# A change to a kernel

A Trainium2 kernel in Tile for eight cores. Each change is traced through the code before it is run; then its result is given, and at the end why.

## The inputs

From the reference program:

~~~python
D_MODEL = 1024
BATCH = 1
SEQ = 1024
DEPTH = 1
CTX_LEN = 256
GRID_W = 64
D_CONV = 1024
CONV_W = 3
N_Q_HEADS = 8
N_KV_HEADS = 2
HEAD_DIM = 128
GROUP = N_Q_HEADS // N_KV_HEADS
ROPE_THETA = 10000.0
D_FF = 2816
Q_BLOCK = 128
EPS = 1e-6
N_MOD = 9
Q_W = N_Q_HEADS * HEAD_DIM
KV_W = N_KV_HEADS * HEAD_DIM
PIECE_WIDTHS = (D_CONV, D_CONV, D_CONV, Q_W, KV_W, KV_W, 2 * D_MODEL)
D_IN = int(sum(PIECE_WIDTHS))
SPLITS = tuple(int(s) for s in np.cumsum(PIECE_WIDTHS)[:-1])
kernel_name = "hybrid_shortconv_gqa_macaron_dit_layer"
_drawn_inputs = setup_float32
def setup_float32(seed: int = 0) -> dict:
    key = jax.random.key(0)
    ks = jax.random.split(key, 24)
    def nrm(k, shape, scale):
        return jax.random.normal(k, shape, jnp.float32) * scale
    def gain(k, shape):
        return 1.0 + 0.1 * jax.random.normal(k, shape, jnp.float32)
    L = DEPTH
    return {
        "x": nrm(ks[0], (BATCH, SEQ, D_MODEL), 1.0),
        "c": nrm(ks[1], (BATCH, D_MODEL), 1.0),
        "ctx": nrm(ks[2], (BATCH, CTX_LEN, D_MODEL), 1.0),
        "c_ctx": nrm(ks[3], (D_MODEL,), 1.0),
        "w_mod": nrm(ks[4], (L, D_MODEL, N_MOD * D_MODEL), 0.5 * D_MODEL ** -0.5),
        "b_mod": nrm(ks[5], (L, N_MOD * D_MODEL), 0.02),
        "norm1_g": gain(ks[6], (L, D_MODEL)),
        "norm2_g": gain(ks[7], (L, D_MODEL)),
        "norm3_g": gain(ks[8], (L, D_MODEL)),
        "ffn1_w_in": nrm(ks[9], (L, D_MODEL, 2 * D_FF), D_MODEL ** -0.5),
        "ffn1_w_out": nrm(ks[10], (L, D_FF, D_MODEL), D_FF ** -0.5),
        "w_in": nrm(ks[11], (L, D_MODEL, D_IN), D_MODEL ** -0.5),
        "conv_w": nrm(ks[12], (L, CONV_W, D_CONV), CONV_W ** -0.5),
        "q_norm_g": gain(ks[13], (L, HEAD_DIM)),
        "k_norm_g": gain(ks[14], (L, HEAD_DIM)),
        "w_branch_conv": nrm(ks[15], (L, D_CONV, D_MODEL), D_CONV ** -0.5),
        "w_branch_attn": nrm(ks[16], (L, Q_W, D_MODEL), Q_W ** -0.5),
        "w_out": nrm(ks[17], (L, D_MODEL, D_MODEL), D_MODEL ** -0.5),
        "ffn2_w_in": nrm(ks[18], (L, D_MODEL, 2 * D_FF), D_MODEL ** -0.5),
        "ffn2_w_out": nrm(ks[19], (L, D_FF, D_MODEL), D_FF ** -0.5),
        "final_g": gain(ks[20], (D_MODEL,)),
    }
def setup_float32(seed=0):
    import zlib
    import numpy as np
    out = dict(_drawn_inputs(seed))
    spreads = {}
    factors = {'ctx': 8.0,
     'c_ctx': 5.192,
     'b_mod': 2.722,
     'norm1_g': 3.453,
     'norm3_g': 4.015,
     'q_norm_g': 8.0,
     'k_norm_g': 8.0}
    for name, (base, spread) in spreads.items():
        noise = np.random.default_rng([zlib.crc32(name.encode()), seed]).standard_normal(out[name].shape)
        drawn = base * np.exp(spread * noise) if base else spread * noise
        out[name] = __import__('jax').numpy.asarray(drawn.astype(out[name].dtype))
    for name, factor in factors.items():
        out[name] = (out[name] * factor).astype(out[name].dtype)
    return out
def setup_inputs():
    return {k: jnp.asarray(v).astype(jnp.bfloat16) for k, v in setup_float32(0).items()}
~~~

## The kernel

This version passes the check below. Parts that the changes do not touch are left out, as marked.

~~~python
from contextlib import ExitStack
import ml_dtypes
import numpy as np
from concourse import mybir, bass
from concourse.libnrt import (
    TRN2_NUM_CORES_PER_NODE,
    PhysicalAddress,
    get_dma_mask_from_physical,
    logical_to_physical_core_id,
)
from concourse.kernels.custom_comms.operand import DstId, remote_transfer
NODE = TRN2_NUM_CORES_PER_NODE
GR = [list(range(8))]
BF = mybir.dt.bfloat16
F32 = mybir.dt.float32
ACT = mybir.ActivationFunctionType
ALU = mybir.AluOpType
AX = mybir.AxisListType
T4 = ("core_a", "core_b")
P = 128
KD = 8
D = 1024
HID = 1408
NJ = 11
EPS = 1e-6
NT = 322
CH = ((130, 322), (0, 130))
KO = (0, 1, 2, 4, 3, 6, 5, 7)
LT = (194, 0)
HCH = ((0, 2), (2, 3), (5, 3), (8, 3))
def input_shard_spec():
    return {
        "ctx": (None, T4, None),
        "ffn1_w_out": (None, "hbm", None),
        "ffn2_w_out": (None, "hbm", None),
        "conv_w": (None, None, "hbm"),
        "w_out": (None, "hbm", None),
        "w_branch_conv": (None, None, "hbm"),
        "w_branch_attn": (None, None, "hbm"),
    }
def phys_of_rank(arm, r):
    lg = arm.logical - arm.logical % 8 + r
    return logical_to_physical_core_id(lg, arm.node_id_4, trn_type="TRN2")
def n_arms():
    same = all(
        logical_to_physical_core_id(l, 0, trn_type="TRN2")
        == logical_to_physical_core_id(l, 1, trn_type="TRN2")
        for l in range(NODE)
    )
    return NODE if same else 4 * NODE
def send(tc, cc, sem, plan, each, barrier_aps, wait_of=None):
    for arm in tc.SwitchCoreId([mybir.EngineType.Pool], n=n_arms()):
        me = arm.logical % 8
        taken, transfers = 0, []
        peers = []
        for r, dst, src in plan(me):
            pd = phys_of_rank(arm, r)
            peers.append((get_dma_mask_from_physical(arm.pa.phys, pd), PhysicalAddress.from_phys(pd), dst, src))
        for reach, pa, dst, src in sorted(peers, key=lambda v: v[0].bit_count()):
            free = reach & ~taken
            mine = [e for e in range(16) if free >> e & 1][:each]
            assert len(mine) == each
            mask = sum(1 << e for e in mine)
            taken |= mask
            transfers.append(
                remote_transfer(
                    dst_ids=[DstId(rid=pa.rid, pnc=pa.pnc)],
                    dma_engine_mask=mask,
                    remote_sem=sem.sem,
                    src=src,
                    dst=dst,
                )
            )
        if transfers:
            cc.remote_dma_fused(transfers)
        else:
            cc.wait_entry_barrier(synchronizes=barrier_aps)
        if wait_of is not None:
            n, acq = wait_of(me)
            if n:
                cc.wait_inc(sem, n, acquire=acq)
def exchange(tc, dst, src):
    with tc.collective(replica_groups=GR, alternate_barrier_sems=True, shared_outs=[dst], sems=1) as cc:
        send(tc, cc, cc.sems[0], lambda me: [(me ^ 1, dst, src)], 16, [dst])
        cc.wait_inc(cc.sems[0], 16, acquire=[dst])
def exchange_parts(tc, parts):
    with tc.collective(replica_groups=GR, alternate_barrier_sems=True, shared_outs=[d for d, _ in parts], sems=len(parts)) as cc:
        for sem, (dst, src) in zip(cc.sems, parts):
            send(tc, cc, sem, lambda me: [(me ^ 1, dst, src)], 16, [dst])
        for sem, (dst, src) in zip(cc.sems, parts):
            cc.wait_inc(sem, 16, acquire=[dst])
def gather16(tc, dst, src):
    with tc.collective(replica_groups=GR, alternate_barrier_sems=True, shared_outs=[dst], sems=1) as cc:
        inc = cc.remote_dma_broadcast_einops(dst, src, remote_sem=cc.sems[0], repeat="R p f -> S (R p) f")
        cc.wait_inc(cc.sems[0], inc, acquire=[dst])
def after(tc, inst, *on):
    for o in on:
        tc.add_manual_dep(
            inst.ins,
            o.ins.name,
            mybir.DependencyInfo(mybir.DependencyClass.Sync, mybir.DependencyReason.DATA),
            reason="weights behind an exchange",
        )
# ... lines 104 to 110 left out
        ax, half, f = d // 64, (d // 32) % 2, d % 32
# ... lines 112 to 119 left out
    ident = np.eye(128, dtype=np.float32)
# ... lines 121 to 124 left out
def kernel(tc, ins, outs):
# ... lines 126 to 134 left out
    ow = nc.sync.snap(1 - w)
    V, S_, G, Tn = nc.vector, nc.scalar, nc.gpsimd, nc.tensor
    E = mybir.EngineType
    with ExitStack() as top:
        pool = top.enter_context(tc.tile_pool(name="main", bufs=1))
        es = top.enter_context(ExitStack())
        pes = top.enter_context(ExitStack())
        dram = top.enter_context(tc.tile_pool(name="dram", bufs=1, space=bass.MemoryType.DRAM))
        g3d = dram.tile([1, D], F32, name="g3d")
        early = es.enter_context(tc.tile_pool(name="early", bufs=1))
        pp = pes.enter_context(tc.tile_pool(name="psum", bufs=8, space=bass.MemoryType.PSUM))
        top.enter_context(tc.manual_schedule(engines={E.PE, E.Activation, E.DVE, E.SP}))
        def ps(dt=F32):
            return pp.tile([P, 512] if dt == F32 else [P, 1024], dt, name="ps", tag="ps")
        def preload(name):
            S_.preload_act_table_set(name)
        LNEXP, EXPT, SILU = "natural_log_exp_and_others", "exp_and_others", "silu_and_others"
        vecc = early.tile([16, P], BF, name="vecc")
        vec = early.tile([80, P], BF, name="vec")
        vec2 = early.tile([30, P], BF, name="vec2")
        idb = pool.tile([P, 2, P], BF, name="idb")
        S_.dma_start(out=idb[:], in_=ident_d[:])
        S_.dma_start(out=vecc[0:8], in_=ins["c"][:].rearrange("o (k p) -> (o k) p", p=P))
        S_.dma_start(out=vecc[8:16], in_=ins["c_ctx"][:].rearrange("(k p) -> k p", p=P))
        S_.dma_start(out=vec[0:72], in_=ins["b_mod"][:].rearrange("o (k p) -> (o k) p", p=P))
        S_.dma_start(out=vec[72:80], in_=ins["norm1_g"][:].rearrange("o (k p) -> (o k) p", p=P))
        G.dma_start(out=vec2[0:8], in_=ins["norm2_g"][:].rearrange("o (k p) -> (o k) p", p=P))
        G.dma_start(out=vec2[8:16], in_=ins["norm3_g"][:].rearrange("o (k p) -> (o k) p", p=P))
        G.dma_start(out=vec2[16:28], in_=ins["conv_w"][0].rearrange("j (k p) -> (j k) p", p=P))
        G.dma_start(out=vec2[28:29], in_=ins["q_norm_g"][:, :])
        G.dma_start(out=vec2[29:30], in_=ins["k_norm_g"][:, :])
        ident, swap = idb[:, 0], idb[:, 1]
        ones = pool.tile([P, P], BF, name="ones")
        V.memset(ones[:], 1.0 / D)
        ones_h = pool.tile([P, P], BF, name="ones_h")
        V.memset(ones_h[:], 1.0 / 128)
        epst = pool.tile([P, 1], F32, name="epst")
        V.memset(epst[:], EPS)
        st = pool.tile([P, 3], F32, name="st")
        V.memset(st[:], 1.0)
        warm = pool.tile([P, 256], BF, name="warm")
        V.memset(warm[:], 0.0)
        def warm_up(n):
            for _ in range(n):
                Tn.matmul(wps[:, 0:256], warm[:, 0:P], warm[:], start=True, stop=True)
        wps = ps()
        warm_up(17)
        wm1 = early.tile([P, KD, 256], BF, name="wm1")
        nc.sync.dma_start(out=wm1[:], in_=ins["w_mod"][0][:, bass.ds(pid * 256, 256)].rearrange("(k p) c -> p k c", p=P))
        xl = [pool.tile([P, D], BF, name=f"xl{i}", tag=f"tmp{i}") for i in range(2)]
        xc = pool.tile([66, D], BF, name="xc", tag="tmp2")
# ... lines 186 to 190 left out
        def load_ffn_in(name, n, ci, gate=(), gate_b=(), throttle=False):
            j0, nj = HCH[ci]
            wt = pool.tile([P, 2, KD, nj * P], BF, name=f"{n}_{ci}", tag=f"ffn_in_{ci}")
            for ab in range(2):
                d = nc.sync.dma_start(
                    out=wt[:, ab],
                    in_=ins[name][0][:, bass.ds(w * HID + (ab * 2 * HID + j0 * P), nj * P)].rearrange("(k p) c -> p k c", p=P),
                )
                after(tc, d, *(gate if ab == 0 else gate_b or gate))
                if throttle:
                    if len(chain) >= 2:
                        after(tc, d, chain[-2])
                    chain.append(d)
            return wt
        chain = []
        def load_ffn_out(name, n, gate=(), throttle=False):
            tiles = []
            for i, (j0, nj) in enumerate(((0, 6), (6, 5))):
                wt = pool.tile([P, nj, D], BF, name=f"{n}_{i}", tag=f"ffn_out_{i}")
                for a, b in ((0, 3), (3, nj)):
                    d = nc.sync.dma_start(
                        out=wt[:, a:b], in_=ins[name][0][(j0 + a) * P : (j0 + b) * P, :].rearrange("(k p) c -> p k c", p=P)
                    )
                    after(tc, d, *gate)
                    if throttle:
                        after(tc, d, chain[-2])
                        chain.append(d)
                tiles.append(wt)
            return lambda i: tiles[0][:, i] if i < 6 else tiles[1][:, i - 6]
        vT = pool.tile([P, 126], F32, name="vT")
# ... lines 221 to 223 left out
        V.tensor_copy(out=vT[:, 0:16], in_=pv[:, 0:16])
        sc = pool.tile([P, KD, 2], BF, name="sc")
        ce = pool.tile([P, 16], F32, name="ce")
# ... lines 227 to 238 left out
        modT = pool.tile([P, 72, 2], F32, name="modT")
        row = early.tile([2, 256], F32, name="row1")
        rows = early.tile([16, 256], F32, name="rows1")
        row2 = early.tile([14, P], F32, name="row2")
        rows2 = early.tile([112, P], F32, name="rows2")
        col2 = early.tile([P, 7, 2], F32, name="col2")
        identf = pool.tile([P, P], F32, name="identf")
        xT = pool.tile([P, KD, NT], F32, name="xT")
        hT = pool.tile([P, KD, NT], BF, name="hT")
        sq = [pool.tile([P, KD, b - a], BF, name=f"sq{c}") for c, (a, b) in enumerate(CH)]
        def x_in(src, rows_, off):
            pt = ps(BF)
            for k in range(KD):
                Tn.transpose(pt[:, k * P : k * P + rows_], src[0:rows_, k * P : (k + 1) * P], ident[0:rows_, 0:rows_])
            V.tensor_copy(out=xT[:, :, off : off + rows_], in_=pt[:].rearrange("p (k n) -> p k n", n=P)[:, :, 0:rows_])
        def mod_finish(rows_, nblk, first):
            pt = ps()
            for j in range(nblk):
                Tn.transpose(pt[:, j * 16 : (j + 1) * 16], rows_[:, j * P : (j + 1) * P], identf[0:16, 0:16])
            V.tensor_add(
                out=modT[:, first : first + 8 * nblk].rearrange("p (r j) e -> p j r e", j=nblk),
                in0=pt[:, 0 : nblk * 16].rearrange("p (j r e) -> p j r e", j=nblk, e=2),
                in1=bT[:, first : first + 8 * nblk].rearrange("p (r j) -> p j r", j=nblk).unsqueeze(3).to_broadcast([P, nblk, 8, 2]),
            )
        SRC = ((xl[0], P, 194, "snd0"), (xl[1], P, 0, "snd1"), (xc, 66, 128, "rcv0"))
        xs = [pool.tile([r, D], BF, name=f"xs{i}", tag=tg) for i, (_, r, _, tg) in enumerate(SRC)]
        pm = ps()
# ... lines 266 to 269 left out
        V.tensor_copy(out=vT[:, 16:96], in_=pv[:, 0:80])
# ... lines 271 to 276 left out
        f1 = [load_ffn_in("ffn1_w_in", "f1", 0, gate_b=(row_ready,))]
        for ci in range(1, 4):
            f1.append(load_ffn_in("ffn1_w_in", "f1", ci))
        wm2 = early.tile([P, KD, 896], BF, name="wm2")
        nc.sync.dma_start(out=wm2[:], in_=ins["w_mod"][0][:, bass.ds(2048 + pid * 896, 896)].rearrange("(k p) c -> p k c", p=P))
        f1o = load_ffn_out("ffn1_w_out", "f1o")
        tab = pool.tile([P, 2, 256], F32, name="tab")
        nc.sync.dma_start(out=tab[:], in_=tab_d[bass.ds(t, 1)].rearrange("o p c n -> p (o c) n"))
        hmask = pool.tile([P, 2], F32, name="hmask")
        nc.sync.dma_start(out=hmask[:], in_=mask_d[bass.ds(t, 1)].rearrange("o p c -> p (o c)"))
        rstd = pool.tile([P, NT], F32, name="rstd")
        def rstd_of(mean_sq, dst):
            S_.activation(dst, mean_sq, ACT.Ln, bias=epst[:])
            S_.activation(dst, dst, ACT.Exp, scale=-0.5)
        def col_sums(pm, o, c, n):
            for k in range(KD):
                Tn.matmul(pm[:, o : o + n], ones[:], sq[c][:, k, 0:n], start=k == 0, stop=k == KD - 1)
        rstd_of(st[:], st[:])
        preload(SILU)
        V.tensor_copy(out=identf[:], in_=ident)
        hp = [ps(BF) for _ in range(4)]
        def xhat(lo, hi):
            for h in range(4):
                ks = slice(2 * h, 2 * h + 2)
                V.tensor_mul(out=hT[:, ks, lo:hi], in0=xT[:, ks, lo:hi], in1=rstd[:, lo:hi].unsqueeze(1).to_broadcast([P, 2, hi - lo]))
        def affine(a, b, parts, on_act=(0, 1, 4, 6)):
            for k in KO:
                for lo, hi, e in parts:
                    if k in on_act:
                        S_.activation(hT[:, k, lo:hi], hT[:, k, lo:hi], ACT.Identity, scale=a[:, k, e : e + 1], bias=b[:, k, e : e + 1])
                    else:
                        V.tensor_scalar(hT[:, k, lo:hi], hT[:, k, lo:hi], a[:, k, e : e + 1], b[:, k, e : e + 1], ALU.mult, ALU.add)
        def mod_ab(sh, scl, gi):
            a = pool.tile([P, KD, 2], F32, name=f"modA{sh}")
            V.scalar_tensor_tensor(
                a[:], modT[:, scl * 8 : scl * 8 + 8], 1.0, gT[gi].unsqueeze(2).to_broadcast([P, KD, 2]), ALU.add, ALU.mult
            )
            return a, modT[:, sh * 8 : sh * 8 + 8]
        for i, (src, r, off, _) in enumerate(SRC):
            V.tensor_scalar(xs[i][:], src[:], st[0:r, i : i + 1], None, ALU.mult)
        for i, (src, r, off, _) in enumerate(SRC):
            if i == 2:
                mod_finish(rows, 2, 0)
                a1, b1 = mod_ab(0, 1, 0)
            for k in range(KD):
                o = (k % 2) * 512 + off
                Tn.transpose(hp[k // 2][:, o : o + r], xs[i][:, k * P : (k + 1) * P], ident[0:r, 0:r])
        for k in range(KD):
            for lo, hi, e in ((0, NT, 0), (130, 194, 1)):
                src = hp[k // 2][:, (k % 2) * 512 + lo : (k % 2) * 512 + hi]
                if k not in (2, 3, 7):
                    V.tensor_scalar(hT[:, k, lo:hi], src, a1[:, k, e : e + 1], b1[:, k, e : e + 1], ALU.mult, ALU.add)
                else:
                    S_.activation(hT[:, k, lo:hi], src, ACT.Identity, scale=a1[:, k, e : e + 1], bias=b1[:, k, e : e + 1])
        h1 = pool.tile([P, NJ, NT], BF, name="h1")
        def ffn_in(tiles, lo, hi, hook=None):
            n = hi - lo
            jj = 0
            for ci, (j0, nj) in enumerate(HCH):
                for j in range(nj):
                    if 2 * n <= 512:
                        pa = ps()
                        A, B = pa[:, 0:n], pa[:, n : 2 * n]
                    else:
                        pa, pb = ps(), ps()
                        A, B = pa[:, 0:n], pb[:, 0:n]
                    for ab, dst in enumerate((A, B)):
                        for i, k in enumerate(KO):
                            Tn.matmul(dst, tiles[ci][:, ab, k, j * P : (j + 1) * P], hT[:, k, lo:hi], start=i == 0, stop=i == KD - 1)
                    sl = pool.tile([P, NT], BF, name="sl", tag="sl", bufs=2)
                    S_.activation(sl[:, 0:n], A, ACT.Silu)
                    V.tensor_mul(out=h1[:, j0 + j, lo:hi], in0=sl[:, 0:n], in1=B)
                    jj += 1
                    if hook:
                        hook(jj)
        def mod2(jj):
            if jj <= 3:
                x_in(*SRC[jj - 1][0:3])
            if jj == 5:
                pv = ps(BF)
                Tn.transpose(pv[:, 0:30], vec2[:], ident[0:30, 0:30])
                V.tensor_copy(out=vT[:, 96:126], in_=pv[:, 0:30])
            if jj == 7:
                pm = ps()
                for j in range(7):
                    for k in range(KD):
                        Tn.matmul(pm[:, 2 * j : 2 * j + 2], wm2[:, k, j * P : j * P + P], sc[:, k], start=k == 0, stop=k == KD - 1)
                V.tensor_copy(out=col2[:].rearrange("p j e -> p (j e)"), in_=pm[:, 0:14])
            if jj == 8:
                pm = ps()
                Tn.transpose(pm[0:14, 0:P], col2[:].rearrange("p j e -> p (j e)"), identf[:])
                V.tensor_copy(out=row2[:], in_=pm[0:14, 0:P])
                gather16(tc, rows2[:], row2[:])
        ffn_in(f1, 0, NT, mod2)
        snd = [pool.tile([P, KD, b - a], BF, name=f"snd{c}") for c, (a, b) in enumerate(CH)]
        rcv = [pool.tile([P, KD, b - a], BF, name=f"rcv{c}") for c, (a, b) in enumerate(CH)]
        PARTS = (((130, 194, 1), (194, 322, 0)), ((0, 130, 0),))
        def f1o_mm(c, d):
            a, b = CH[c]
            pm = ps()
            for i in range(NJ):
                Tn.matmul(pm[:, 0 : b - a], f1o(i)[:, d * P : (d + 1) * P], h1[:, i, a:b], start=i == 0, stop=i == NJ - 1)
            return pm
        def f1o_out(c, d, pm, act):
            a = CH[c][0]
            for lo, hi, e in PARTS[c]:
                dst, g = snd[c][:, d, lo - a : hi - a], gate1[:, d, e : e + 1]
                if act:
                    S_.activation(dst, pm[:, lo - a : hi - a], ACT.Copy, scale=g)
                else:
                    V.tensor_scalar(dst, pm[:, lo - a : hi - a], g, None, ALU.mult)
        def x1_own(c):
            a, b = CH[c]
            V.tensor_add(out=xT[:, :, a:b], in0=xT[:, :, a:b], in1=snd[c][:])
        pt = ps()
# ... lines 392 to 396 left out
        gate1 = pool.tile([P, KD, 2], F32, name="gate1")
# ... lines 398 to 403 left out
        gate2 = pool.tile([P, KD, 1], F32, name="gate2")
# ... lines 405 to 407 left out
        gqk = pool.tile([P, 2], F32, name="gqk")
        V.tensor_scalar(gqk[:, 0:1], vT[:, 124:125], 128.0 ** -0.5, None, ALU.mult)
        V.tensor_copy(out=gqk[:, 1:2], in_=vT[:, 125:126])
        diag = pool.tile([P, 12, P], BF, name="diag")
# ... lines 412 to 417 left out
        mid = es.enter_context(tc.tile_pool(name="mid", bufs=1, reuse_waits="tile"))
        wb = mid.tile([P, 2, KD, 512], BF, name="wb", tag="wb")
        wo = mid.tile([P, 4, D], BF, name="wo", tag="wo")
        win = ExitStack()
        wpool = win.enter_context(tc.tile_pool(name="win", bufs=1, reuse_waits="tile"))
        wi = {}
        def load_wi(nme, segs, where=wpool, tag=None, shape=None, gate=()):
            tot = sum(g[1] for g in segs)
            wt = where.tile([P, KD, tot], BF, name=f"wi_{nme}", tag=tag or f"wi_{nme}")
            o = 0
            for base, ln in segs:
                d = nc.sync.dma_start(
                    out=wt[:, :, o : o + ln], in_=ins["w_in"][0][:, bass.ds(w * ln + base, ln)].rearrange("(k p) c -> p k c", p=P)
                )
                after(tc, d, *gate)
                o += ln
            wi[nme] = wt
# ... lines 435 to 438 left out
        def x1_add(c):
            a, b = CH[c]
            for h in range(2):
                ks = slice(4 * h, 4 * h + 4)
                r = V.tensor_add(out=xT[:, ks, a:b], in0=xT[:, ks, a:b], in1=rcv[c][:, ks])
                S_.activation(sq[c][:, ks], xT[:, ks, a:b], ACT.Square)
            return r
        def norm2(c):
            a, b = CH[c]
            pm = ps()
            col_sums(pm, 0, c, b - a)
            rstd_of(pm[:, 0 : b - a], rstd[:, a:b])
        def norm2_apply(c):
            xhat(*CH[c])
            affine(a2, b2, PARTS[c])
# ... lines 454 to 463 left out
        f2 = []
        qT = pool.tile([P, 4, 256], BF, name="qT", tag="yf1")
        msg = pool.tile([P, 640], BF, name="msg")
        kvr = pool.tile([P, 4, 640], BF, name="kvr")
        uw = pool.tile([P, 4, 258], BF, name="uw")
        bg = pool.tile([P, 4, 256], BF, name="bg", tag="yf0")
        gt = pool.tile([P, 8, 256], BF, name="gt")
        h = hT
        def rope_norm(pq, nh, n, tok, gcol, dst, ctx_n=0):
            tot = ctx_n + nh * n
            qg = pool.tile([P, 512], BF, name="qg", tag="qg", bufs=2)
            S_.activation(qg[:, 0:tot], pq[:, 0:tot], ACT.Copy, scale=gqk[:, gcol : gcol + 1])
            qs = pool.tile([P, 512], BF, name="qs", tag="qs", bufs=2)
            S_.activation(qs[:, 0:tot], pq[:, 0:tot], ACT.Square)
            def rest():
# ... lines 479 to 482 left out
                r = pool.tile([P, 512], F32, name="rq", tag="tmp2")
# ... lines 484 to 486 left out
                t1 = pool.tile([P, 512], F32, name="t1", tag="tmp0")
                t2 = pool.tile([P, 512], F32, name="t2", tag="tmp1")
# ... lines 489 to 495 left out
            return rest
        def kv_part(c, behind=lambda: None):
            a = CH[c][0]
            cn, lt = (64, LT[c]) if c == 0 else (0, LT[c])
# ... lines 500 to 513 left out
        def conv_in(c, ct):
# ... lines 515 to 521 left out
            cgs = pool.tile([P, 130], BF, name="cgs", tag="cgs", bufs=2)
            S_.copy(out=cgs[:, 0:m], in_=pc[:, 130 : 130 + m])
            V.tensor_mul(out=uw[:, ct, 1 + c * P : 1 + c * P + P], in0=cgs[:, 0:P], in1=pc[:, 260 : 260 + P])
            if c == 1:
                hl = pool.tile([P, 2], F32, name="hl", tag="hl", bufs=2)
# ... lines 527 to 529 left out
        def q_part(c):
            lt = LT[c]
            pq = ps()
            for hh in range(4):
                for k in range(KD):
                    Tn.matmul(pq[:, hh * P : hh * P + P], wi["q"][:, k, hh * P : hh * P + P], h[:, k, lt : lt + P], start=k == 0, stop=k == KD - 1)
            return rope_norm(pq, 4, P, c * P, 0, qT[:, :, c * P : c * P + P])
# ... lines 537 to 540 left out
        def load_wb(i, nme, gate=()):
            for lo, src in ((0, w), (4, ow)):
                d = nc.sync.dma_start(out=wb[:, i, lo : lo + 4], in_=ins[nme][0][bass.ds(src * 512, 512), :].rearrange("(k p) c -> p k c", p=P))
                after(tc, d, *gate)
# ... lines 545 to 556 left out
        with tc.collective(replica_groups=GR, alternate_barrier_sems=True, shared_outs=[kvr[:]], sems=1) as cc:
            send(tc, cc, cc.sems[0], lambda me: [(2 * tt + me % 2, kvr[:, me // 2], msg[:]) for tt in range(4)], 4, [kvr[:]])
            cc.wait_inc(cc.sems[0], 16, acquire=[kvr[:]])
        rq0 = q_part(0)
        conv_in(0, 1)
# ... lines 562 to 566 left out
        late = es.enter_context(tc.tile_pool(name="late", bufs=1, reuse_waits="tile"))
        yown = late.tile([P, 4, 256], BF, name="yown")
        yoth = late.tile([P, 4, 256], BF, name="yoth")
        aps = ExitStack()
        pes.close()
        pS = aps.enter_context(tc.tile_pool(name="psS", bufs=2, space=bass.MemoryType.PSUM, reuse_waits="tile"))
        pF = aps.enter_context(tc.tile_pool(name="psF", bufs=2, space=bass.MemoryType.PSUM, reuse_waits="tile"))
        def psf(dt=F32):
            return pF.tile([P, 512] if dt == F32 else [P, 1024], dt, name="pf", tag="pf")
        vtx = late.tile([P, 4, 64], BF, name="vtx")
        vcx = late.tile([P, 2, P], BF, name="vcx")
        G.tensor_copy(out=vtx[:], in_=kvr[:, :, 576:640])
        oown = [late.tile([P, 4, P], BF, name=f"oown{c}") for c in range(2)]
        ooth = [late.tile([P, 4, P], BF, name=f"ooth{c}") for c in range(2)]
        m1 = [late.tile([P, 4, P], F32, name=f"m1{c}") for c in range(2)]
        mm = [late.tile([P, 4, P], BF, name=f"mm{c}") for c in range(2)]
        v4 = lambda ap: ap.rearrange("p (k n) -> p k n", k=4)
        def scores(u):
            c, hh = divmod(u, 4)
            q = qT[:, hh, c * P : c * P + P]
            s = pS.tile([P, 1536], F32, name="s", tag="s")
            Tn.matmul(s[:, 0:512], q, kvr[:, 0:2, 0:256], start=True, stop=True)
            Tn.matmul(s[:, 512:1024], q, kvr[:, 2:4, 0:256], start=True, stop=True)
            Tn.matmul(s[:, 1024:1280], q, kvr[:, 0:4, 256:320], start=True, stop=True)
            return s
        def row_max(s):
            mx = late.tile([P, 1], F32, name="mx", tag="mx", bufs=3)
            V.tensor_reduce(mx[:], s[:, 0:1280], AX.X, ALU.max, negate=True)
            return s, mx
        def soft(s, mx):
            pb = late.tile([P, 1280], BF, name="pb", tag="pb", bufs=3)
            sm = late.tile([P, 1], F32, name="sm", tag="sm", bufs=3)
            S_.activation(pb[:], s[:, 0:1280], ACT.Exp, bias=mx[:], accum_out=sm[:])
            return pb, sm
        def normalize(pb, sm):
            V.reciprocal(sm[:], sm[:])
            for a in (0, 640):
                V.tensor_scalar(pb[:, a : a + 640], pb[:, a : a + 640], sm[:], None, ALU.mult)
        def p_transpose(pb, banks=None):
            pT = late.tile([P, 10, P], BF, name="pT", tag="pT", bufs=2)
            ev = []
            for g in range(2):
                pt = banks[:, g * 512 : g * 512 + 512].bitcast(BF) if banks is not None else psf(BF)[:]
                for i in range(5):
                    Tn.transpose(pt[:, i * P : i * P + P], pb[:, (g * 5 + i) * P : (g * 5 + i + 1) * P], ident)
                ev.append((pT[:, g * 5 : g * 5 + 5].rearrange("p a b -> p (a b)"), pt[:, 0:640]))
            for dst, src in ev:
                S_.copy(out=dst, in_=src)
            return pT
        def p_v(u, pT, po=None):
            c, hh = divmod(u, 4)
            po = psf()[:] if po is None else po
            for i in range(10):
                vt = kvr[:, i // 2, 320 + (i % 2) * P : 448 + (i % 2) * P] if i < 8 else vcx[:, i - 8]
                Tn.matmul(po[:, 0:P], vt, pT[:, i], start=i == 0, stop=i == 9)
            S_.copy(out=oown[c][:, hh], in_=po[:, 0:P])
        def gate_part(c, i, cts=range(4), tanh=True):
# ... lines 624 to 631 left out
            if not tanh:
                z = pool.tile([P, n, P], F32, name="z", tag="tmp0")
# ... lines 634 to 641 left out
        def gate_tanh():
            late_tanh.pop()()
        def branch(c, i, alloc, cts=range(4), mid=None):
            cs = slice(c * P, c * P + P)
            py = alloc()
            n = len(cts)
            ks = slice(cts[0], cts[0] + n)
            for o, ct in enumerate(cts):
                if mid and o == 2:
                    mid()
                for j in range(KD):
                    if i == 0:
                        src = yown[:, j, cs] if j < 4 else yoth[:, j - 4, cs]
                    else:
                        src = oown[c][:, j] if j < 4 else ooth[c][:, j - 4]
                    Tn.matmul(py[:, o * P : o * P + P], wb[:, i, j, ct * P : ct * P + P], src, start=j == 0, stop=j == KD - 1)
            gts = gt[:, i * 4 + cts[0] : i * 4 + cts[0] + n, cs]
            if i == 0:
                V.scalar_tensor_tensor(m1[c][:, ks], gts, 1.0, v4(py[:, 0:512])[:, 0:n], ALU.add, ALU.mult)
            else:
                m2 = pool.tile([P, 4, P], F32, name="m2", tag="tmp2")
                V.scalar_tensor_tensor(m2[:], gts, 1.0, v4(py[:, 0:512]), ALU.add, ALU.mult)
                return V.tensor_add(out=mm[c][:], in0=m1[c][:], in1=m2[:])
        x2s = [s[:].rearrange("p k n -> p (k n)")[:, 0 : KD * P].rearrange("p (k n) -> p k n", k=KD) for s in snd]
        x2r = [s[:].rearrange("p k n -> p (k n)")[:, 0 : KD * P].rearrange("p (k n) -> p k n", k=KD) for s in rcv]
        def w_out_part(c, pms):
            for hf, pm in enumerate(pms):
                ks = slice(4 * hf, 4 * hf + 4)
                for o in range(4):
                    dd = 4 * hf + o
                    for i in range(4):
                        Tn.matmul(pm[:, o * P : o * P + P], wo[:, i, dd * P : dd * P + P], mm[c][:, i], start=i == 0, stop=i == 3)
                V.tensor_mul(out=x2s[c][:, ks], in0=v4(pm[:, 0:512]), in1=gate2[:, ks].to_broadcast([P, 4, P]))
            exchange_parts(tc, [(x2r[c][:, ks], x2s[c][:, ks]) for ks in (slice(0, 4), slice(4, 8))])
        def x2_own(c):
            V.tensor_add(out=xT[:, :, LT[c] : LT[c] + P], in0=xT[:, :, LT[c] : LT[c] + P], in1=x2s[c])
        def x2_add(c):
            lt = LT[c]
            for hf in range(2):
                ks = slice(4 * hf, 4 * hf + 4)
                r = V.tensor_add(out=xT[:, ks, lt : lt + P], in0=xT[:, ks, lt : lt + P], in1=x2r[c][:, ks])
                S_.activation(sq[c][:, ks, 0:P], xT[:, ks, lt : lt + P], ACT.Square)
            return r
        def norm3(c, alloc):
            lt = LT[c]
            pm = alloc()
            col_sums(pm, 0, c, P)
            rstd_of(pm[:, 0:P], rstd[:, lt : lt + P])
            xhat(lt, lt + P)
            affine(a3, b3, ((lt, lt + P, 0),))
# ... lines 692 to 697 left out
        def conv(cp):
            py = psf()
            for i in range(2):
                ct = 2 * cp + i
                for j in range(3):
                    Tn.matmul(py[:, i * 256 : i * 256 + 256], diag[:, j * 4 + ct], uw[:, ct, j : j + 256], start=j == 0, stop=j == 2)
            V.tensor_mul(out=yown[:, 2 * cp : 2 * cp + 2], in0=bg[:, 2 * cp : 2 * cp + 2], in1=py[:].rearrange("p (a n) -> p a n", a=2))
        def v_ctx():
            pt = psf(BF)
            for i in range(2):
                Tn.transpose(pt[:, i * P : i * P + P], vtx[:, 2 * i : 2 * i + 2].rearrange("p a b -> p (a b)"), ident)
            V.tensor_copy(out=vcx[:].rearrange("p a b -> p (a b)"), in_=pt[:, 0:256])
# ... lines 710 to 713 left out
        y_got = late.tile([P, 1], BF, name="y_got")
# ... lines 715 to 727 left out
        for u in range(6):
# ... lines 729 to 738 left out
            if u == 3:
                exchange(tc, ooth[0][:], oown[0][:])
            p0, p1, s2 = p1, p2, s3
        pss = lambda: pS.tile([P, 1536], F32, name="s", tag="s")
        pT6 = p_transpose(p0[0], pss())
        p_v(5, pT)
        preload(LNEXP)
        normalize(*p1)
        w_out_part(0, (pss(), psf()))
# ... lines 748 to 751 left out
        p_v(7, pT7)
        exchange(tc, ooth[1][:], oown[1][:])
        x2_add(0)
        branch(1, 0, pss, mid=lambda: norm3(0, psf))
        preload(SILU)
        gate_tanh()
        o_got = late.tile([P, 1], BF, name="o_got")
        o_mark = G.tensor_copy(out=o_got[:], in_=ooth[1][:, 0, 0:1])
        f2.append(load_ffn_in("ffn2_w_in", "f2", 3, gate=(o_mark,), throttle=True))
        f2o = load_ffn_out("ffn2_w_out", "f2o", throttle=True)
        fgb = pool.tile([P, D], BF, name="fgb", tag="tmp3")
        nc.sync.dma_start(out=fgb[:], in_=ins["final_g"][:].unsqueeze(0).to_broadcast([P, D]))
        g3row = [pool.tile([P, 512], F32, name=f"g3row{i}", tag=f"tmp{i}") for i in range(2)]
        fs = [[late.tile([P, 512], BF, name=f"fs{c}{hf}") for hf in range(2)] for c in range(2)]
        for hf in range(2):
            hs = slice(hf * 512, hf * 512 + 512)
            nc.sync.dma_start(out=g3row[hf][:], in_=g3d[:, hs].to_broadcast([P, 512]))
            nc.sync.dma_start(out=fs[1][hf][:], in_=ins["b_mod"][:, 8 * D + hf * 512 : 8 * D + hf * 512 + 512].to_broadcast([P, 512]))
        aps.close()
        pp = es.enter_context(tc.tile_pool(name="psum2", bufs=8, space=bass.MemoryType.PSUM, reuse_waits="tile"))
        x2tok = mid.tile([P, 2, D], F32, name="x2tok", tag="wo")
        gat = mid.tile([P, 2, 3, D], BF, name="gat", tag="wb")
        G.memset(gat[:], 0.0)
        res = [late.tile([P, D], BF, name=f"res{c}") for c in range(2)]
        junk = pool.tile([P, D], BF, name="junk", tag="tmp2")
        x2h = pool.tile([P, KD, P], BF, name="x2h", tag="yf0")
        x2l = pool.tile([P, KD, P], BF, name="x2l", tag="yf1")
        def x2_split(c):
            x2 = xT[:, :, LT[c] : LT[c] + P]
            S_.copy(out=x2h[:], in_=x2)
            V.tensor_sub(out=x2l[:], in0=x2, in1=x2h[:])
        def x2_rows(c):
            for hf in range(2):
                pt = ps()
                for k in range(4):
                    for i, src in enumerate((x2h, x2l)):
                        Tn.matmul(pt[:, k * P : k * P + P], src[:, hf * 4 + k], ident, start=i == 0, stop=i == 1)
                S_.copy(out=x2tok[:, c, hf * 512 : hf * 512 + 512], in_=pt[:])
        fr = [[late.tile([P, 512], BF, name=f"fr{c}{hf}") for hf in range(2)] for c in range(2)]
        def ffn2_out(c):
            lt = LT[c]
            for hf in range(2):
                hs = slice(hf * 512, hf * 512 + 512)
                pm = ps()
                for i in range(NJ):
                    Tn.matmul(pm[:], h1[:, i, lt : lt + P], f2o(i)[:, hs], start=i == 0, stop=i == NJ - 1)
                V.scalar_tensor_tensor(fs[c][hf][:], pm[:], 0.5, g3row[hf][:], ALU.mult, ALU.mult)
                exchange(tc, fr[c][hf][:], fs[c][hf][:])
                V.tensor_add(out=x2tok[:, c, hs], in0=x2tok[:, c, hs], in1=fs[c][hf][:])
        yf_of = {}
        new_yf = lambda: [pool.tile([P, 512], F32, name=f"yf{i}", tag=f"yf{i}") for i in range(2)]
        ss = [late.tile([P, 3], F32, name=f"ss{c}") for c in range(2)]
        def finish(c):
            yf = yf_of[0] if c else yf_of.setdefault(0, new_yf())
            for hf in range(2):
                hs = slice(hf * 512, hf * 512 + 512)
                V.tensor_add(out=x2tok[:, c, hs], in0=x2tok[:, c, hs], in1=fr[c][hf][:])
                S_.activation(junk[:, hs], x2tok[:, c, hs], ACT.Square, scale=1.0 / 32, accum_out=ss[c][:, hf : hf + 1])
                V.tensor_mul(out=yf[hf][:], in0=x2tok[:, c, hs], in1=fgb[:, hs])
            V.tensor_add(out=ss[c][:, 2:3], in0=ss[c][:, 0:1], in1=ss[c][:, 1:2])
            rstd_of(ss[c][:, 2:3], ss[c][:, 2:3])
            V.tensor_scalar(res[c][:, 0:512], yf[0][:], ss[c][:, 2:3], None, ALU.mult)
            S_.activation(res[c][:, 640:1024], yf[1][:, 128:512], ACT.Copy, scale=ss[c][:, 2:3])
            V.tensor_scalar(res[c][:, 512:640], yf[1][:, 0:128], ss[c][:, 2:3], None, ALU.mult)
            with tc.collective(replica_groups=GR, alternate_barrier_sems=True, shared_outs=[gat[:, c]], sems=1) as cc:
                def plan(me):
                    if me < 2:
                        return []
                    rs = slice(64 * (me % 2), 64 * (me % 2) + 64)
                    return [(0, gat[rs, c, me // 2 - 1], res[c][rs])]
                send(tc, cc, cc.sems[0], plan, 8, [gat[:, c]], wait_of=lambda me: (48 if me == 0 else 0, [gat[:, c]]))
            nc.sync.dma_start(out=out[0][c * P : c * P + P, :], in_=res[c][:])
            nc.sync.dma_start(out=out[0].rearrange("(t c p) d -> c p t d", t=4, c=2)[c][:, 1:4], in_=gat[:, c])
        def hook(jj):
            if jj == 2:
                branch(1, 1, ps)
            if jj == 4:
                w_out_part(1, (ps(), ps()))
                x2_own(1)
            if jj == 5:
                x2_split(0)
            if jj == 10:
                x2_rows(0)
            if jj == 9:
                x2_add(1)
        ffn_in(f2, LT[0], LT[0] + P, hook)
        preload(LNEXP)
        norm3(1, ps)
        preload(SILU)
        for hf in range(2):
            V.tensor_add(out=g3row[hf][:], in0=g3row[hf][:], in1=fs[1][hf][:])
        ffn2_out(0)
        def hook2(jj):
            if jj == 1:
                x2_split(1)
            if jj == 5:
                x2_rows(1)
            if jj == 6:
                preload(LNEXP)
                finish(0)
                preload(SILU)
        ffn_in(f2, LT[1], LT[1] + P, hook2)
        preload(LNEXP)
        ffn2_out(1)
        finish(1)
~~~

## The check

Each version is built for the chip and then run in the instruction-level simulator with its race detector on. The run must end, and the outputs must be finite and agree with the reference within bounds. A version can fail by a data race, a semaphore race, a deadlock, NaN or inf, wrong values, a read of memory that it has not written, or a refusal by the build. The simulator fills memory that was never written with NaN and refuses most reads of bytes that still belong to an earlier tile. Tile gives a tile its slot at its first write; tiles of one tag take their slots in the order in which the code first writes them, while other ready work may be reordered; a deadlock over slots is found when the kernel is built.

## Change 1, to the kernel above

~~~diff
--- before.py
+++ after.py
@@ -32,7 +32,7 @@
     return {
         "ctx": (None, T4, None),
         "ffn1_w_out": (None, "hbm", None),
-        "ffn2_w_out": (None, "hbm", None),
+        "ffn2_w_out": (None, None, "hbm"),
         "conv_w": (None, None, "hbm"),
         "w_out": (None, "hbm", None),
         "w_branch_conv": (None, None, "hbm"),
@@ -329,7 +329,7 @@
                 else:
                     S_.activation(hT[:, k, lo:hi], src, ACT.Identity, scale=a1[:, k, e : e + 1], bias=b1[:, k, e : e + 1])
         h1 = pool.tile([P, NJ, NT], BF, name="h1")
-        def ffn_in(tiles, lo, hi, hook=None):
+        def ffn_in(tiles, lo, hi, put, hook=None):
             n = hi - lo
             jj = 0
             for ci, (j0, nj) in enumerate(HCH):
@@ -345,7 +345,7 @@
                             Tn.matmul(dst, tiles[ci][:, ab, k, j * P : (j + 1) * P], hT[:, k, lo:hi], start=i == 0, stop=i == KD - 1)
                     sl = pool.tile([P, NT], BF, name="sl", tag="sl", bufs=2)
                     S_.activation(sl[:, 0:n], A, ACT.Silu)
-                    V.tensor_mul(out=h1[:, j0 + j, lo:hi], in0=sl[:, 0:n], in1=B)
+                    V.tensor_mul(out=put(j0 + j), in0=sl[:, 0:n], in1=B)
                     jj += 1
                     if hook:
                         hook(jj)
@@ -367,7 +367,7 @@
                 Tn.transpose(pm[0:14, 0:P], col2[:].rearrange("p j e -> p (j e)"), identf[:])
                 V.tensor_copy(out=row2[:], in_=pm[0:14, 0:P])
                 gather16(tc, rows2[:], row2[:])
-        ffn_in(f1, 0, NT, mod2)
+        ffn_in(f1, 0, NT, lambda j: h1[:, j], mod2)
         snd = [pool.tile([P, KD, b - a], BF, name=f"snd{c}") for c, (a, b) in enumerate(CH)]
         rcv = [pool.tile([P, KD, b - a], BF, name=f"rcv{c}") for c, (a, b) in enumerate(CH)]
         PARTS = (((130, 194, 1), (194, 322, 0)), ((0, 130, 0),))
@@ -755,91 +755,116 @@
         branch(1, 0, pss, mid=lambda: norm3(0, psf))
         preload(SILU)
         gate_tanh()
+        x2w = [late.tile([P, 4, P], F32, name=f"x2w{c}") for c in range(2)]
+        def x2_half(c):
+            nc.sync.dma_start(out=x2w[c][:], in_=xT[:, bass.ds(w * 4, 4), LT[c] : LT[c] + P])
+        x2_half(0)
         o_got = late.tile([P, 1], BF, name="o_got")
         o_mark = G.tensor_copy(out=o_got[:], in_=ooth[1][:, 0, 0:1])
         f2.append(load_ffn_in("ffn2_w_in", "f2", 3, gate=(o_mark,), throttle=True))
-        f2o = load_ffn_out("ffn2_w_out", "f2o", throttle=True)
-        fgb = pool.tile([P, D], BF, name="fgb", tag="tmp3")
-        nc.sync.dma_start(out=fgb[:], in_=ins["final_g"][:].unsqueeze(0).to_broadcast([P, D]))
-        g3row = [pool.tile([P, 512], F32, name=f"g3row{i}", tag=f"tmp{i}") for i in range(2)]
-        fs = [[late.tile([P, 512], BF, name=f"fs{c}{hf}") for hf in range(2)] for c in range(2)]
-        for hf in range(2):
-            hs = slice(hf * 512, hf * 512 + 512)
-            nc.sync.dma_start(out=g3row[hf][:], in_=g3d[:, hs].to_broadcast([P, 512]))
-            nc.sync.dma_start(out=fs[1][hf][:], in_=ins["b_mod"][:, 8 * D + hf * 512 : 8 * D + hf * 512 + 512].to_broadcast([P, 512]))
+        f2o = []
+        for i, (tag, half) in enumerate((("ffn_out_0", w), ("ffn_out_1", ow))):
+            wt = pool.tile([P, NJ, 512], BF, name=f"f2o_{i}", tag=tag)
+            for a, b in ((0, 6), (6, NJ)):
+                d = nc.sync.dma_start(
+                    out=wt[:, a:b], in_=ins["ffn2_w_out"][0][bass.ds(half * HID + a * P, (b - a) * P), :].rearrange("(k p) c -> p k c", p=P)
+                )
+                after(tc, d, chain[-2])
+                chain.append(d)
+            f2o.append(wt)
+        fgb = pool.tile([P, 512], BF, name="fgb", tag="tmp3")
+        nc.sync.dma_start(out=fgb[:], in_=ins["final_g"][bass.ds(w * 512, 512)].unsqueeze(0).to_broadcast([P, 512]))
+        g3row = pool.tile([P, 512], F32, name="g3row", tag="tmp1")
+        g3b = late.tile([P, 512], BF, name="g3b")
+        nc.sync.dma_start(out=g3row[:], in_=g3d[:, bass.ds(w * 512, 512)].to_broadcast([P, 512]))
+        nc.sync.dma_start(out=g3b[:], in_=ins["b_mod"][:, bass.ds(w * 512 + 8 * D, 512)].to_broadcast([P, 512]))
         aps.close()
         pp = es.enter_context(tc.tile_pool(name="psum2", bufs=8, space=bass.MemoryType.PSUM, reuse_waits="tile"))
-        x2tok = mid.tile([P, 2, D], F32, name="x2tok", tag="wo")
-        gat = mid.tile([P, 2, 3, D], BF, name="gat", tag="wb")
-        G.memset(gat[:], 0.0)
-        res = [late.tile([P, D], BF, name=f"res{c}") for c in range(2)]
-        junk = pool.tile([P, D], BF, name="junk", tag="tmp2")
-        x2h = pool.tile([P, KD, P], BF, name="x2h", tag="yf0")
-        x2l = pool.tile([P, KD, P], BF, name="x2l", tag="yf1")
+        h1f = h1[:].rearrange("p j n -> p (j n)")
+        h2 = [h1f[:, c * HID : c * HID + HID].rearrange("p (j n) -> p j n", j=NJ) for c in range(2)]
+        h2r = [late.tile([P, NJ, P], BF, name=f"h2r{c}") for c in range(2)]
+        x2tok = mid.tile([P, 2, 512], F32, name="x2tok", tag="wo")
+        PW = 516
+        gat = mid.tile([P, 2, 8, PW // 2], F32, name="gat", tag="wb")
+        gab = gat[:].rearrange("p c r n -> p (c r n)").bitcast(BF).rearrange("p (c r n) -> p c r n", c=2, r=8)
+        junk = pool.tile([P, 512], BF, name="junk", tag="tmp2")
+        x2h = pool.tile([P, 4, P], BF, name="x2h", tag="yf0")
+        x2l = pool.tile([P, 4, P], BF, name="x2l", tag="yf1")
+        yt = late.tile([P, 512], F32, name="yt")
+        r4 = late.tile([P, 2, 12], F32, name="r4")
         def x2_split(c):
-            x2 = xT[:, :, LT[c] : LT[c] + P]
-            S_.copy(out=x2h[:], in_=x2)
-            V.tensor_sub(out=x2l[:], in0=x2, in1=x2h[:])
+            S_.copy(out=x2h[:], in_=x2w[c][:])
+            V.tensor_sub(out=x2l[:], in0=x2w[c][:], in1=x2h[:])
         def x2_rows(c):
-            for hf in range(2):
-                pt = ps()
-                for k in range(4):
-                    for i, src in enumerate((x2h, x2l)):
-                        Tn.matmul(pt[:, k * P : k * P + P], src[:, hf * 4 + k], ident, start=i == 0, stop=i == 1)
-                S_.copy(out=x2tok[:, c, hf * 512 : hf * 512 + 512], in_=pt[:])
-        fr = [[late.tile([P, 512], BF, name=f"fr{c}{hf}") for hf in range(2)] for c in range(2)]
+            pt = ps()
+            for k in range(4):
+                for i, src in enumerate((x2h, x2l)):
+                    Tn.matmul(pt[:, k * P : k * P + P], src[:, k], ident, start=i == 0, stop=i == 1)
+            S_.copy(out=x2tok[:, c], in_=pt[:])
+        def swap_hidden(c, a, b):
+            exchange(tc, h2r[c][:, a:b], h2[c][:, a:b])
         def ffn2_out(c):
-            lt = LT[c]
-            for hf in range(2):
-                hs = slice(hf * 512, hf * 512 + 512)
-                pm = ps()
-                for i in range(NJ):
-                    Tn.matmul(pm[:], h1[:, i, lt : lt + P], f2o(i)[:, hs], start=i == 0, stop=i == NJ - 1)
-                V.scalar_tensor_tensor(fs[c][hf][:], pm[:], 0.5, g3row[hf][:], ALU.mult, ALU.mult)
-                exchange(tc, fr[c][hf][:], fs[c][hf][:])
-                V.tensor_add(out=x2tok[:, c, hs], in0=x2tok[:, c, hs], in1=fs[c][hf][:])
-        yf_of = {}
-        new_yf = lambda: [pool.tile([P, 512], F32, name=f"yf{i}", tag=f"yf{i}") for i in range(2)]
-        ss = [late.tile([P, 3], F32, name=f"ss{c}") for c in range(2)]
+            pm = [ps(), ps()]
+            mine = [(h2[c], f2o[0], i) for i in range(NJ)]
+            his = [(h2r[c], f2o[1], i) for i in range(NJ)]
+            for part in (mine, his[0:6], his[6:]):
+                for q in range(2):
+                    for src, wt, i in part:
+                        Tn.matmul(
+                            pm[q][:, 0:256], src[:, i], wt[:, i, q * 256 : q * 256 + 256],
+                            start=part is mine and i == 0, stop=i == NJ - 1 and part is not mine,
+                        )
+            for q in range(2):
+                qs = slice(q * 256, q * 256 + 256)
+                V.scalar_tensor_tensor(yt[:, qs], pm[q][:, 0:256], 0.5, g3row[:, qs], ALU.mult, ALU.mult)
+                V.tensor_add(out=yt[:, qs], in0=yt[:, qs], in1=x2tok[:, c, qs])
+                S_.activation(
+                    junk[:, qs], yt[:, qs], ACT.Square, scale=1.0 / 32,
+                    accum_out=gat[:, c, 0, 256 + q : 257 + q],
+                )
+                V.tensor_mul(out=gab[:, c, 0, qs], in0=yt[:, qs], in1=fgb[:, qs])
+            with tc.collective(replica_groups=GR, alternate_barrier_sems=True, shared_outs=[gat[:, c, 1:8]], sems=1) as cc:
+                send(
+                    tc, cc, cc.sems[0], lambda me: [(0, gat[:, c, me], gat[:, c, 0])] if me else [], 8, [gat[:, c, 1:8]],
+                    wait_of=lambda me: (56 if me == 0 else 0, [gat[:, c, 1:8]]),
+                )
         def finish(c):
-            yf = yf_of[0] if c else yf_of.setdefault(0, new_yf())
-            for hf in range(2):
-                hs = slice(hf * 512, hf * 512 + 512)
-                V.tensor_add(out=x2tok[:, c, hs], in0=x2tok[:, c, hs], in1=fr[c][hf][:])
-                S_.activation(junk[:, hs], x2tok[:, c, hs], ACT.Square, scale=1.0 / 32, accum_out=ss[c][:, hf : hf + 1])
-                V.tensor_mul(out=yf[hf][:], in0=x2tok[:, c, hs], in1=fgb[:, hs])
-            V.tensor_add(out=ss[c][:, 2:3], in0=ss[c][:, 0:1], in1=ss[c][:, 1:2])
-            rstd_of(ss[c][:, 2:3], ss[c][:, 2:3])
-            V.tensor_scalar(res[c][:, 0:512], yf[0][:], ss[c][:, 2:3], None, ALU.mult)
-            S_.activation(res[c][:, 640:1024], yf[1][:, 128:512], ACT.Copy, scale=ss[c][:, 2:3])
-            V.tensor_scalar(res[c][:, 512:640], yf[1][:, 0:128], ss[c][:, 2:3], None, ALU.mult)
-            with tc.collective(replica_groups=GR, alternate_barrier_sems=True, shared_outs=[gat[:, c]], sems=1) as cc:
-                def plan(me):
-                    if me < 2:
-                        return []
-                    rs = slice(64 * (me % 2), 64 * (me % 2) + 64)
-                    return [(0, gat[rs, c, me // 2 - 1], res[c][rs])]
-                send(tc, cc, cc.sems[0], plan, 8, [gat[:, c]], wait_of=lambda me: (48 if me == 0 else 0, [gat[:, c]]))
-            nc.sync.dma_start(out=out[0][c * P : c * P + P, :], in_=res[c][:])
-            nc.sync.dma_start(out=out[0].rearrange("(t c p) d -> c p t d", t=4, c=2)[c][:, 1:4], in_=gat[:, c])
+            sums = gat[:, c, :, 256:258]
+            V.tensor_add(out=r4[:, c, 0:8], in0=sums[:, :, 0], in1=sums[:, :, 1])
+            pair = r4[:, c, 0:8].rearrange("p (t e) -> p t e", e=2)
+            r = r4[:, c, 8:12]
+            V.tensor_add(out=r, in0=pair[:, :, 0], in1=pair[:, :, 1])
+            rstd_of(r, r)
+            orow = out[0].rearrange("(t c p) (e d) -> c p t e d", t=4, c=2, e=2)[c]
+            for tt in (3, 0, 1, 2):
+                y = gab[:, c, 2 * tt : 2 * tt + 2, 0:512]
+                if tt == 3:
+                    S_.activation(y, y, ACT.Copy, scale=r[:, tt : tt + 1])
+                else:
+                    V.tensor_scalar(y, y, r[:, tt : tt + 1], None, ALU.mult)
+            for tt in range(4):
+                nc.sync.dma_start(out=orow[:, tt], in_=gab[:, c, 2 * tt : 2 * tt + 2, 0:512])
         def hook(jj):
             if jj == 2:
                 branch(1, 1, ps)
+                x2_split(0)
             if jj == 4:
                 w_out_part(1, (ps(), ps()))
                 x2_own(1)
-            if jj == 5:
-                x2_split(0)
-            if jj == 10:
+            if jj == 6:
                 x2_rows(0)
+                swap_hidden(0, 0, 6)
+                G.memset(gat[:, 0], 0.0)
             if jj == 9:
                 x2_add(1)
-        ffn_in(f2, LT[0], LT[0] + P, hook)
+                x2_half(1)
+        ffn_in(f2, LT[0], LT[0] + P, lambda j: h2[0][:, j], hook)
+        swap_hidden(0, 6, NJ)
+        G.memset(gat[:, 1], 0.0)
         preload(LNEXP)
         norm3(1, ps)
         preload(SILU)
-        for hf in range(2):
-            V.tensor_add(out=g3row[hf][:], in0=g3row[hf][:], in1=fs[1][hf][:])
+        V.tensor_add(out=g3row[:], in0=g3row[:], in1=g3b[:])
         ffn2_out(0)
         def hook2(jj):
             if jj == 1:
@@ -847,10 +872,10 @@
             if jj == 5:
                 x2_rows(1)
             if jj == 6:
-                preload(LNEXP)
-                finish(0)
-                preload(SILU)
-        ffn_in(f2, LT[1], LT[1] + P, hook2)
+                swap_hidden(1, 0, 6)
+        ffn_in(f2, LT[1], LT[1] + P, lambda j: h2[1][:, j], hook2)
+        swap_hidden(1, 6, NJ)
         preload(LNEXP)
+        finish(0)
         ffn2_out(1)
         finish(1)
~~~

### Trace

1. Hunks in order.
 - `ffn2_w_out` is sharded on its columns instead of its rows.
 - `ffn_in` gains `put`, and the first call passes `h1[:, j]`.
 - New `x2w` (late) is filled by `x2_half` on the SP queue.
 - `f2o` becomes two tiles [P,11,512] on tags `ffn_out_0` and `ffn_out_1`. `fgb`, `g3row` and `g3b` cover 512 columns.
 - `h2` views alias `h1`, and `h2r` is received. `x2tok` is halved. `gat` is [P,2,8,258] F32 on tag `wb`, with the bf16 view `gab`.
 - `fs`, `fr`, `res`, `ss` and the `yf` tiles go.
 - `ffn2_out` sums both hidden halves into two PSUM tiles and sends to core 0. `finish` normalizes there.
 - The hooks move `x2_split`, `x2_rows` and the memsets.

2. Weights. The input is now [1,2816,512] per core. The load takes `bass.ds(half * HID + a * P, (b - a) * P)`. For w=1, half=1, a=6 the rows are 2176 to 2815, inside 2816. Tile 0 holds half `w` and tile 1 half `ow`. The core's own hidden units come from `w * HID` in `load_ffn_in`, and the peer's are the `ow` ones. `mine` pairs `h2` with `f2o[0]`, and `his` pairs `h2r` with `f2o[1]`, so the pairing is right. `chain[-2]` exists, because the throttled `f2` load just before appends two entries.

3. Aliasing of `h2` on `h1`. `h1f` has 11·322 = 3542 elements; `h2[0]` takes 0..1407 and `h2[1]` 1408..2815. The FFN1 values were last read by `f1o_mm`, whose result feeds xT, long before. Could the second `ffn_in` overwrite `h2[0]` during the peer transfer or the matmuls of `ffn2_out(0)`? No, the ranges are disjoint. `put(j)` is [P,128], matching `sl[:, 0:n]` with n=128.

4. Is the exchanged part complete? `HCH` gives j = 0,1 / 2,3,4 / 5,6,7 / 8,9,10. At jj=6, j=5 has been written, and `swap_hidden(0, 0, 6)` sends 0..5. After the loop, 6..10 go. The same holds for c=1. Each `exchange` waits 16 with `acquire=[dst]`, so `h2r` is landed before the `his` matmuls read it. Both cores of the pair meet these collectives in the same order.

5. PSUM accumulation. Per q, `mine` i=0 starts; `his[0:6]` has i 0..5 and never stops; `his[6:]` stops at i=10. `part is mine` is true only for the first list, as slices are new lists. The two groups interleave, but `pm[0]` and `pm[1]` are separate tiles in separate banks. The Trainium skill's PSUM page makes the bits belong to a bank and quadrant, so neither start clears the other. Output of 256 fp32 columns fits one bank.

6. x2 half. `x2_half(c)` reads `xT[:, bass.ds(w * 4, 4), ...]`, blocks 0-3 or 4-7, that is, output columns `w*512`. This matches `g3row`, `fgb` and the weight columns. For c=0 it follows `x2_add(0)`. For c=1 it follows `x2_add(1)` at jj=9, with `x2_own(1)` at jj=4. `x2_split(0)` at jj=2 waits on the DMA's write of `x2w[0]`; `x2_split(1)` follows in `hook2`. xT is full on both cores of the pair, from own plus received halves.

7. Slots. `x2h`/`x2l` take yf0/yf1 after `bg` (read by conv) and `qT` (read by scores), both earlier in code. `x2tok` takes `wo` at jj=6, after `w_out_part(1)` at jj=4. `gat` takes `wb` at jj=6, after `branch(1,1)` at jj=2. `junk` takes tmp2 after the `m2` of that branch. Every first write stands behind the old tile's readers in code order, so no slot cycle arises.

8. `gat` layout. One row is 258 F32 = 516 bf16; `gab[..., 0:512]` covers words 0..255, and the two sums sit in words 256 and 257. All 258 words of row 0 are written by V and by `accum_out` before the send. The memset of `gat[:, 0]` precedes these in code, and `gat[:, 1]`'s is issued before `ffn2_out(0)`. Could the memset wipe a remote row? `shared_outs=[gat[:, c, 1:8]]` puts the entry barrier behind accesses to those rows.

9. Semaphore count. Seven senders with `each`=8 give 56, and the wait is 56 on core 0. The removed plan had six senders and 48, so 8 per sender agrees. Core 0 sends nothing and takes `wait_entry_barrier`. Core 1 is the neighbour for which exchanges use 16 engines, so 8 are free. Other cores do not wait, and their rows 1..7 stay zero from the memset.

10. `finish`. Ranks 2t and 2t+1 form token quarter t; each supplies two partial sums. Square with scale 1/32 gives sum/1024, so `r` holds the mean. On other cores zero rows give Ln(EPS), which is finite. `orow` maps (t c p) and (e d), with e the rank parity, as columns were split by `w`. `w`'s definition is left out; the `me ^ 1` and `me // 2` plans fit its being the parity. In-place scaling adds one bf16 rounding. `Ln` and `Exp` follow `preload(LNEXP)`.

11. Does waiting order close a cycle? Core 0's Pool waits 56 before `swap_hidden(1, 0, 6)`. The other cores' first-chunk sends need the c=0 swaps, already past. PE waits on `his` in `ffn2_out(0)` behind `norm3(1)`, which needs `x2r`, exchanged at jj=4. No loop.

12. Space. The printed old tiles, padded to 32 bytes: main 146,624 (including tmp3 at 2,048), mid 24,576, late 40,768, together 211,968. The skill's 208 KiB is 212,992. New: `ffn_out_1` 10,240 to 11,264 (+1,024); `wb` +128; late loses 12,352 and gains 4,096+1,024+5,632+2,048+96 = 12,896 (+544). That gives 213,664, or 212,640 if `fgb` alone sizes tmp3, since it falls to 1,024.

13. Correction to step 12: the limit is stated as approximate, and the point where `early` and `win` close is left out. The total therefore cannot be settled; a refusal for space stays a real possibility without a line that proves it.

14. Forecast. Order, counts, slots, column halves and PSUM flags hold. The riskiest new access is the peers' write into `gat[:, c, me]` on core 0, closed by `shared_outs` over rows 1:8 and the wait of 56. The leading doubt is a refusal for space; next come the left-out lines. A pass is expected.

Verdict before the run: it passes the check (chance of passing: 66 in 100).

### Result

The version passed the check.

## Why change 1 passed

A near version produced NaN or inf:

~~~text
concourse.bass_interp.WorkerFailure: Worker process crashed during simulation: 2 (exit code 1)
Worker 2 raised bass_rust.NonfiniteError: gat_6773 has 2 nan elements, 0.0030281007751937986%
~~~

From that version to this one:

~~~diff
--- before.py
+++ after.py
@@ -786,5 +786,6 @@
         x2tok = mid.tile([P, 2, 512], F32, name="x2tok", tag="wo")
         PW = 516
-        gat = mid.tile([P, 2, 8, PW], BF, name="gat", tag="wb")
+        gat = mid.tile([P, 2, 8, PW // 2], F32, name="gat", tag="wb")
+        gab = gat[:].rearrange("p c r n -> p (c r n)").bitcast(BF).rearrange("p (c r n) -> p c r n", c=2, r=8)
         junk = pool.tile([P, 512], BF, name="junk", tag="tmp2")
         x2h = pool.tile([P, 4, P], BF, name="x2h", tag="yf0")
@@ -820,7 +821,7 @@
                 S_.activation(
                     junk[:, qs], yt[:, qs], ACT.Square, scale=1.0 / 32,
-                    accum_out=gat[:, c, 0, 512 + 2 * q : 514 + 2 * q].bitcast(F32),
+                    accum_out=gat[:, c, 0, 256 + q : 257 + q],
                 )
-                V.tensor_mul(out=gat[:, c, 0, qs], in0=yt[:, qs], in1=fgb[:, qs])
+                V.tensor_mul(out=gab[:, c, 0, qs], in0=yt[:, qs], in1=fgb[:, qs])
             with tc.collective(replica_groups=GR, alternate_barrier_sems=True, shared_outs=[gat[:, c, 1:8]], sems=1) as cc:
                 send(
@@ -829,5 +830,5 @@
                 )
         def finish(c):
-            sums = gat[:, c].rearrange("p r n -> p (r n)").bitcast(F32).rearrange("p (r n) -> p r n", r=8)[:, :, 256:258]
+            sums = gat[:, c, :, 256:258]
             V.tensor_add(out=r4[:, c, 0:8], in0=sums[:, :, 0], in1=sums[:, :, 1])
             pair = r4[:, c, 0:8].rearrange("p (t e) -> p t e", e=2)
@@ -837,5 +838,5 @@
             orow = out[0].rearrange("(t c p) (e d) -> c p t e d", t=4, c=2, e=2)[c]
             for tt in (3, 0, 1, 2):
-                y = gat[:, c, 2 * tt : 2 * tt + 2, 0:512]
+                y = gab[:, c, 2 * tt : 2 * tt + 2, 0:512]
                 if tt == 3:
                     S_.activation(y, y, ACT.Copy, scale=r[:, tt : tt + 1])
@@ -843,5 +844,5 @@
                     V.tensor_scalar(y, y, r[:, tt : tt + 1], None, ALU.mult)
             for tt in range(4):
-                nc.sync.dma_start(out=orow[:, tt], in_=gat[:, c, 2 * tt : 2 * tt + 2, 0:512])
+                nc.sync.dma_start(out=orow[:, tt], in_=gab[:, c, 2 * tt : 2 * tt + 2, 0:512])
         def hook(jj):
             if jj == 2:
~~~

The riskiest spot is the packed row `gat[:, c, 0]`: 512 bf16 results and two fp32 sums sent as one operand. In the near version `gat` was BF with `PW` 516, and the sums were written through `.bitcast(F32)`. A row then has 128·516 = 66,048 bf16 elements; 2/66,048 is 0.0030281…%, exactly the message's figure. So one row was examined as bf16. Row columns 512 to 515 are halves of the fp32 sums, and a low half is mantissa bits whose exponent field can be all ones by chance. Two of the 256 low halves reading as NaN fits this. The arithmetic need not have gone wrong. The likely reader is the send of `gat[:, c, 0]`; the message names only `gat`.

`gat = mid.tile([P, 2, 8, PW // 2], F32, ...)` prevents this. The sums are read as fp32. A pair of finite bf16 values read as one fp32 word takes its exponent from the upper value, so it is finite too. Results go through `gab`. Deciding rule: the simulator checks the elements that an instruction or a DMA reads, under the dtype of the view through which it reads them; the send of `gat[:, c, 0]` takes no bitcast, so here that is the dtype of `gat`. Whether the near version would harm a chip is not run.

Peers' rows stay ordered by `acquire` on `gat[:, c, 1:8]`.

The trace in hindsight. The forecast was right. Steps 5, 8 and 9 carried it: separate PSUM tiles, complete row 0, and 7·8 = 56. Step 8 counted the words but never tested the dtype under which mixed bytes are examined, which is where the near version failed.

By default `cc.wait_inc` executes nothing and holds no engine; later accesses to `gat[:, c, 1:8]` wait for 56.

The space totals recount: +1,024, +128 and +544, giving 213,664 or 212,640. The 146,624 rests partly on left-out lines; the pass settles that the version fits. That `w` is the rank parity, a guess in step 10, is supported by the values agreeing.

To carry over. When fp32 sums and bf16 data share one sent buffer, check the dtype of the view through which each instruction or DMA reads it (the declared one only where there is no bitcast): fp32 halves read as bf16 can look like NaN, while pairs of finite bf16 read as fp32 stay finite.
